# A change to a kernel

A Trainium2 kernel in raw Bass. Each change is traced through the code before it is run; then its result is given, and at the end why.

## The inputs

From the reference program:

~~~python
D_MODEL = 1024
BATCH = 1
SEQ = 256
DEPTH = 1
HEAD_DIM = 64
N_DIFF_HEADS = D_MODEL // 2 // (2 * HEAD_DIM)
DIFF_WIDTH = N_DIFF_HEADS * 2 * HEAD_DIM
N_DIL_HEADS = D_MODEL // 2 // HEAD_DIM
DIL_WIDTH = N_DIL_HEADS * HEAD_DIM
MIX_WIDTH = DIFF_WIDTH + DIL_WIDTH
DIL_PATTERNS = ((128, 1), (512, 4), (2048, 16))
N_BUCKETS = 32
REL_MAX_DIST = 1024
Q_BLOCK = 128
N_EXPERTS = 16
EC_K = 2
D_FF = 256 * ((8 * D_MODEL // 3 + 255) // 256)
NORM_EPS = 1e-6
SUBLN_EPS = 1e-5
NEG = -1e30
DEPTH_2 = 2
GRID_W = 64
CTX_LEN = 256
N_MIXERS = 3
ROPE_THETA = 10000.0
LN_EPS = 1e-5
RMS_EPS = 1e-6
D_FF_2 = 4 * D_MODEL
MLA_HEADS = 8
MLA_Q_RANK = 512
MLA_KV_RANK = 256
MLA_NOPE = 128
MLA_ROPE = 64
MLA_V = 128
NA_HEADS = 16
NA_HEAD_DIM = D_MODEL // NA_HEADS
NA_WIN_ROWS = 8
NA_WIN_COLS = 16
GQA_HEAD_DIM = 128
GQA_Q_HEADS = D_MODEL // GQA_HEAD_DIM
GQA_KV_HEADS = GQA_Q_HEADS // 4
GQA_GROUP = GQA_Q_HEADS // GQA_KV_HEADS
_drawn_inputs = setup_inputs
def setup_inputs(seed=0):
    out = dict(first_inputs(seed))
    for name, value in second_inputs(seed + 1).items():
        if name != "x":
            out[name + "_2"] = value
    return out
def setup_inputs(seed=0):
    import zlib
    import numpy as np
    out = dict(_drawn_inputs(seed))
    spreads = {}
    factors = {'lam_q1': 3.134,
     'lam_q2': 8.0,
     'subln_g': 4.225,
     'norm2_g': 3.586,
     'norm_f_g': 2.85,
     'mla_q_norm_2': 8.0,
     'mla_kv_norm_2': 8.0,
     'na_b_qkv_2': 8.0,
     'na_rpb_2': 8.0}
    for name, (base, spread) in spreads.items():
        noise = np.random.default_rng([zlib.crc32(name.encode()), seed]).standard_normal(out[name].shape)
        drawn = base * np.exp(spread * noise) if base else spread * noise
        out[name] = __import__('jax').numpy.asarray(drawn.astype(out[name].dtype))
    for name, factor in factors.items():
        out[name] = (out[name] * factor).astype(out[name].dtype)
    return out
~~~

## The kernel

This version passes the check below. Parts that the changes do not touch are left out, as marked.

~~~python
from contextlib import ExitStack
import numpy as np
import concourse.bass as bass
from concourse import mybir
F32 = mybir.dt.float32
ALU = mybir.AluOpType
ACT = mybir.ActivationFunctionType
AX = mybir.AxisListType
P = 128
D = 1024
KC = D // P
S = 256
NT = S // P
# ... lines 14 to 18 left out
CAP = 2 * S // N_EXPERTS
# ... lines 20 to 27 left out
ALPHA = 4.0 ** 0.25
NEG = -1e30
SLOTS, SLOT = 8, 3072
# ... lines 31 to 37 left out
def shape_constants():
# ... lines 39 to 49 left out
    for n, table in enumerate((np.cos(ang) * MLA_SCALE, np.sin(ang) * MLA_SCALE, np.cos(ang), np.sin(ang))):
# ... lines 51 to 64 left out
        self.sem, self.names, self.done = sem, list(names), 0
# ... lines 66 to 69 left out
    def at(self, name):
        return self.names.index(name) + 1
class Count:
    def __init__(self, sem):
        self.sem, self.n = sem, 0
    def take(self, k):
        self.n += k
        return self.n - k
# ... lines 78 to 80 left out
def build(nc, A):
    ctx = ExitStack()
    with nc.Block(no_gpsimd_drain=True) as block, ctx:
        def sem(name):
            return ctx.enter_context(nc.semaphore(name))
        def sb(name, shape, on=None):
            return (on or ctx).enter_context(nc.sbuf_tensor(name, [P] + list(shape), F32))
        ps = ctx.enter_context(nc.psum_tensor("ps", [P, 8, 512], F32))
        ring = sb("ring", [SLOTS, SLOT])
# ... lines 90 to 101 left out
        ident = cst[:, C_ID:C_ID + P]
        flip = cst[:, C_FLIP:C_FLIP + P]
        slot_loaded = [sem(f"slot{i}_loaded") for i in range(SLOTS)]
        job_done = Count(sem("job_done"))
        job_act = Count(sem("job_act_evac"))
        job_dve = Count(sem("job_dve_evac"))
        score_done = Count(sem("score_done"))
        max_done = Count(sem("max_done"))
        exp_done = Count(sem("exp_done"))
        probT_done = Count(sem("probT_done"))
        probT_sb = Count(sem("probT_sb"))
        pv_done = Count(sem("pv_done"))
        out_done = Count(sem("out_done"))
        ada_done = Count(sem("ada_done"))
        mlp_used = Count(sem("mlp_piece_used"))
        turned_sums = Count(sem("mlp_turned_sums"))
# ... lines 118 to 123 stand in the diff
        loads = [0] * SLOTS
        arrival = {}
        fed = [0]
        def plan(src, cols):
            n = len(pieces)
            pieces.append((src, cols))
            loads[n % SLOTS] += 1
            arrival[n] = 16 * loads[n % SLOTS]
            return n
        class Loop:
            def __init__(self, srcs, turns):
                assert len(srcs) % SLOTS == 0
                self.srcs, self.turns, self.n0, self.used = srcs, turns, len(pieces), {}
                for i in range(len(srcs) * turns):
                    if i < SLOTS:
                        plan(*srcs[i](0))
                    else:
                        loads[len(pieces) % SLOTS] += 1
                        arrival[len(pieces)] = 16 * loads[len(pieces) % SLOTS]
                        pieces.append(None)
            def arrived(self, pe, m, i):
                pe.wait_ge(slot_loaded[(self.n0 + i) % SLOTS], m * (16 * len(self.srcs) // SLOTS) + arrival[self.n0 + i])
                return self.n0 + i
            def uses(self, i, s, value, per_turn):
                self.used[i] = (s, value, per_turn)
            def end(self):
                n = len(self.srcs)
                for i in range(n - SLOTS, n):
                    s, value, per = self.used[i]
                    released[self.n0 + n * (self.turns - 1) + i] = (s, value + (self.turns - 1) * per)
            def feed(self, sp):
                assert fed[0] == self.n0 + SLOTS, (fed[0], self.n0)
                n = len(self.srcs)
                def load(m, i, after, turn):
                    s, value, per = self.used[after]
                    src, cols = self.srcs[i](m)
                    dst = slot(self.n0 + i, cols)
                    if len(src.shape) == 3:
                        dst = dst.rearrange("p (k f) -> p k f", k=src.shape[1])
                    sp.wait_ge(s, turn * per + value)
                    sp.dma_start(dst, src).then_inc(slot_loaded[(self.n0 + i) % SLOTS], 16)
                with sp.Fori(0, self.turns - 1) as m:
                    for i in range(SLOTS, n):
                        load(m, i, i - SLOTS, m)
                    for i in range(SLOTS):
                        load(m + 1, i, n - SLOTS + i, m)
                for i in range(SLOTS, n):
                    load(self.turns - 1, i, i - SLOTS, self.turns - 1)
                fed[0] = self.n0 + n * self.turns
        def slot(n, cols):
            return ring[:, n % SLOTS, 0:cols]
        def feed(sp, limit=None):
            while fed[0] < len(pieces) and (limit is None or fed[0] < limit):
                n = fed[0]
                if pieces[n] is None or (n >= SLOTS and n - SLOTS not in released):
                    return
                if n >= SLOTS:
                    sp.wait_ge(*released[n - SLOTS])
                src, cols = pieces[n]
                dst = slot(n, cols)
                if len(src.shape) == 3:
                    dst = dst.rearrange("p (k f) -> p k f", k=src.shape[1])
                sp.dma_start(dst, src).then_inc(slot_loaded[n % SLOTS], 16)
                fed[0] += 1
        def arrived(pe, n):
            pe.wait_ge(slot_loaded[n % SLOTS], arrival[n])
        class Run:
            def __init__(self, jobs, banks=(0, 1, 2, 3)):
                self.jobs, self.banks = jobs, banks
                self.base = job_done.take(len(jobs))
                self.pos, self.count = [], {"act": 0, "dve": 0}
                self.first = {"act": job_act.take(sum(j.on == "act" for j in jobs)),
                              "dve": job_dve.take(sum(j.on == "dve" for j in jobs))}
# ... lines 197 to 199 left out
            def out_of(self, eng, i):
                j = self.jobs[i]
                s = job_act if j.on == "act" else job_dve
                eng.wait_ge(s.sem, self.first[j.on] + self.pos[i])
            def finished(self, eng):
                for on, s in (("act", job_act), ("dve", job_dve)):
                    if self.count[on]:
                        eng.wait_ge(s.sem, self.first[on] + self.count[on])
            def pe(self, pe, lo=0, hi=None):
                seen = set()
                for i, j in list(enumerate(self.jobs))[lo:hi]:
# ... lines 211 to 213 left out
                    for (rows, lo, hi), lhsT, rhs, start, stop, tr, piece in j.mms:
                        if piece is not None and piece not in seen:
                            arrived(pe, piece)
# ... lines 217 to 222 left out
                    for piece in j.last_of:
                        released[piece] = (job_done.sem, self.base + i + 1)
            def ev(self, eng, on, lo=0, hi=None):
                for i, j in list(enumerate(self.jobs))[lo:hi]:
# ... lines 227 to 230 left out
        class Pass(Run):
            def __init__(self, jobs, banks, per, used=None):
                super().__init__(jobs, banks)
                self.per, self.used = per, used
            def part(self, i):
                w = 512 // self.per
                return ps[:, self.banks[i // self.per], w * (i % self.per):w * (i % self.per) + w]
            def pe(self, pe, free=None, beside=None, lo=0, hi=None):
                depth = len(self.jobs[0].mms)
                for k in range(depth)[lo:hi]:
                    if beside is not None:
                        beside(k)
                    for i, j in enumerate(self.jobs):
# ... lines 244 to 246 left out
                        if i == 0:
                            arrived(pe, piece)
                        last = nc.tensor.matmul(self.part(i), lhsT, rhs, start=(k == 0 and i % self.per == 0),
                                                stop=(k == depth - 1), skip_group_check=True)
                        if k == depth - 1:
                            last.then_inc(job_done.sem, 1)
                    if self.used is not None:
                        if k < depth - 1:
                            last.then_inc(self.used, 1)
                            released[piece] = (self.used, k + 1)
                        else:
                            released[piece] = (job_done.sem, self.base + len(self.jobs))
            def ev(self, eng, on):
                for i, j in enumerate(self.jobs):
                    if j.on == on:
                        eng.wait_ge(job_done.sem, self.base + (i // self.per + 1) * self.per)
                        j.evac(self.part(i)).then_inc((job_act if on == "act" else job_dve).sem, 1)
        class Turned(Pass):
            def __init__(self, y, dst, scale, bias, banks=(0, 1, 2, 3)):
                jobs = []
                for c in range(KC):
                    ev, on = turn(c // 2, dst(c), scale(c), bias(c))
# ... lines 269 to 271 left out
            def pe(self, pe, normed):
                for t in range(NT):
                    normed(pe, t)
                    for c in range(KC):
                        last = nc.tensor.transpose(self.part(c)[:, t * P:t * P + P], self.y[:, t, c * P:(c + 1) * P], ident)
# ... lines 277 to 292 left out
        def turn(i, out, scale=None, bias=None, cols=None):
# ... lines 294 to 296 left out
        def transposes(n, src, dst, scale=None, bias=None):
            jobs = []
            for c in range(n):
                mms = [((P, t * P, t * P + P), src(t, c), ident, True, True, True, None) for t in range(NT)]
                ev, on = turn(c, dst(c), scale and scale(c), bias and bias(c), S)
# ... lines 302 to 305 left out
        class Attention:
            def __init__(self, name, units, probs, probsT, fill=None, bank=0):
# ... lines 308 to 310 left out
                self.b = {k: c.take(n) for k, c in (("s", score_done), ("m", max_done), ("e", exp_done),
# ... lines 312 to 319 left out
            def pe_units(self, pe):
                def scores(u):
                    if u >= 2:
                        pe.wait_ge(exp_done.sem, self.b["e"] + u - 1)
                    for lo, hi, lhsT, rhs, start, stop in self.units[u]["scores"]:
                        last = nc.tensor.matmul(ps[:, self.bank + u % 2, lo:hi], lhsT, rhs, start=start, stop=stop,
                                                skip_group_check=True)
# ... lines 327 to 382 left out
            def dve_units(self, dve, own, tally):
# ... lines 384 to 391 left out
                def results(u):
# ... lines 393 to 395 left out
                    for t in range(unit["nt"]):
                        out = unit["out"](t)
                        o = 256 * (u % 2) + t * P
                        part = ps[:, self.bank + 3, o:o + out.shape[1]]
# ... lines 400 to 406 left out
                for u, unit in enumerate(self.units):
# ... lines 408 to 415 left out
                    sums = small[:, 8 + 2 * (u % 4):8 + 2 * (u % 4) + nt]
# ... lines 417 to 419 left out
                    nc.vector.reciprocal(inv, sums).then_inc(own, 1)
                    tally[0] += 1
                    dve.wait_ge(own, tally[0])
                    if unit.get("minus") is not None:
                        nc.vector.tensor_scalar(inv, inv, unit["minus"], None, ALU.mult).then_inc(own, 1)
# ... lines 425 to 430 left out
        class PairAttention:
# ... lines 432 to 443 left out
            def pe(self, pe):
                last_u = len(self.units) - 1
                def scores(u):
                    if u >= 2:
                        pe.wait_ge(self.top, 2 * (u - 1))
                    for b, lo, hi, lhsT, rhs, start, stop in self.units[u]["scores"]:
                        last = nc.tensor.matmul(ps[:, 2 * (u % 2) + b, lo:hi], lhsT, rhs, start=start, stop=stop,
                                                skip_group_check=True)
# ... lines 452 to 523 left out
        class FirstAttention:
# ... lines 525 to 598 left out
            def dve(self, dve):
                n = len(self.units)
                for u in range(n + 1):
# ... lines 602 to 617 left out
                    if unit["lam"] is not None:
                        second = self.columns(2, u, 2, 2)
                        link(dve, nc.vector.tensor_scalar(second, second, unit["lam"], None, ALU.mult))
                    for b in range(2):
                        for t in range(NT):
                            part = self.probs[u % 3][:, b, t * S:t * S + S]
# ... lines 624 to 635 left out
        dve_own = sem("dve_own")
        dve_count = [0]
        def link(dve, ins):
            dve_count[0] += 1
            ins.then_inc(dve_own, 1)
            dve.wait_ge(dve_own, dve_count[0])
# ... lines 642 to 664 left out
        def ln_dve(dve, acts, dves, y, gain, shift, stats, which=""):
# ... lines 666 to 686 left out
        def ln_norm(dve, acts, dves, y, stats, t):
# ... lines 688 to 692 left out
            nc.vector.tensor_scalar(y[:, t, :], y[:, t, :], stats[:, t, 12:13], small[:, 42 + t:43 + t],
                                    ALU.subtract, ALU.mult).then_inc(dves.sem, dves(f"ln_done{t}"))
# ... lines 695 to 701 left out
        def fold_ln(dve, fold, kind, ln_layer, layer, which):
            gain = vcol[:, V_LN + 32 * kind + 8 * ln_layer:V_LN + 32 * kind + 8 * ln_layer + 8]
# ... lines 704 to 709 left out
        def ln_act(act, acts, dves, which=""):
# ... lines 711 to 719 left out
        def ada_piece(pe, layer, i, base, bank0, first=0, last_k=KC - 1):
# ... lines 721 to 728 left out
            released[n] = (ada_done.sem, base + i + 1)
# ... lines 730 to 774 left out
        first = ExitStack()
        h = sb("h", [NT, D], first)
        hT = sb("hT", [KC, S], first)
        early = ExitStack()
# ... lines 779 to 783 left out
        parts = sb("table_parts", [2, 512], early)
# ... lines 785 to 790 left out
        a1 = Steps(sem("p1_act"), ["sq0", "sd", "h1", "silu", "lam"])
# ... lines 792 to 828 left out
        def _(pe):
# ... lines 830 to 833 left out
            pe.wait_ge(a1.sem, a1.at("h1"))
# ... lines 835 to 867 left out
        def _(act):
# ... lines 869 to 891 left out
            nc.scalar.activation(h[:, 1, :], x[:, 1, :], ACT.Identity, scale=small[:, 1:2]).then_inc(a1.sem, a1("h1"))
# ... lines 893 to 1024 left out
        GROUPS = D_FF2 // (2 * P)
# ... lines 1026 to 1065 left out
        LATE = 3
        def plan_mlp(layer):
            ids = {(1, 0): plan(*mlp_piece(layer, 1, 0))}
# ... lines 1069 to 1082 left out
        gate_loaded = Count(sem("gates_loaded"))
# ... lines 1084 to 1089 left out
        def load_gate(eng, n, gate):
            eng.wait_ge(gate_stored, 32 if n < 2 else 64)
            eng.dma_start(gate[:, :], gate_rows[n:n + 1, :].partition_broadcast(P).rearrange("q o d -> q (o d)"))\
               .then_inc(gate_loaded.sem, 16)
# ... lines 1094 to 1109 left out
        v2 = Steps(sem("p2_dve"), ["row3", "subvar", "sub", "mod", "var", "h", "lmax", "aff", "slot", "sel"])
# ... lines 1111 to 1113 left out
        def out_jobs():
            jobs = []
            for t in range(NT):
                for half in range(2):
                    mms = [((P, 0, 512), hT[:, k, t * P:(t + 1) * P], sq_at(id_out, k, 512 * half, 512 * half + 512),
                            k == 0, k == KC - 1, False, id_out[k][0]) for k in range(KC)]
                    part = x[:, t, 512 * half:512 * half + 512]
# ... lines 1121 to 1138 left out
        def gathered(bank):
            gain = vcol[:, V_N2:V_N2 + KC].rearrange("p (c o) -> p c o", o=1).to_broadcast([P, KC, CAP])
# ... lines 1141 to 1143 left out
        def _(pe):
# ... lines 1145 to 1167 left out
            pe.wait_ge(v2.sem, v2.at("slot"))
# ... lines 1169 to 1197 left out
        def _(dve):
# ... lines 1199 to 1216 left out
            for i in (1, 4):
                part = modc[:, 0, 8 * i:8 * i + 8, :]
# ... lines 1219 to 1248 left out
            nc.vector.tensor_scalar(work[0:16, :], affT[0:16, :], -1.0, None, ALU.add).then_inc(v2.sem, v2("slot"))
# ... lines 1250 to 1258 left out
        def one_plus(dve, i):
            part = modc[:, 1, 8 * i:8 * i + 8, :]
            link(dve, nc.vector.tensor_scalar(part, part, 1.0, None, ALU.add))
        ln_loaded = Count(sem("ln_loaded"))
        streams = (x, cx)
        def modulated(layer, which, s, dst, off=0):
# ... lines 1265 to 1267 left out
        def gate_jobs(layer, which, s, gB, on=None):
# ... lines 1269 to 1280 left out
        def gated(bank, part, gate):
            link(nc.vector, nc.vector.tensor_tensor(bank, bank, gate, ALU.mult))
            return nc.vector.scalar_tensor_tensor(part, part, ALPHA, bank, ALU.mult, ALU.add)
        def square_jobs(oT, where, s, gB):
            jobs = []
            for t in range(NT):
                for half in range(2):
                    mms = [((P, 0, 512), oT[:, k, t * P:(t + 1) * P], sq_at(where, k, 512 * half, 512 * half + 512),
                            k == 0, k == KC - 1, False, where[k][0]) for k in range(KC)]
                    part = streams[s][:, t, 512 * half:512 * half + 512]
                    gate = gB[:, 512 * half:512 * half + 512]
# ... lines 1292 to 1479 left out
        gB = view(buf["qpe"], 1, D)[:, 0, :]
# ... lines 1481 to 1506 left out
        for t in range(NT):
            for half in range(2):
                mms = [((P, 0, 512), buf["hT"][:, k, t * P:(t + 1) * P], ctx_w("nv", k, 512 * half, 512), k == 0, k == KC - 1,
                        False, ids_c[f"nv{k // 2}"]) for k in range(KC)]
                def ev(bank, t=t, half=half):
                    part = slice(512 * half, 512 * half + 512)
# ... lines 1513 to 1526 left out
        def expert_pe(pe, e, piece, used, between):
            pe.wait_ge(xe_ready, e + 1)
            pe.wait_ge(e_add, e + 1)
            for i in range(2 * KC):
# ... lines 1531 to 1535 left out
                for j in range(4):
                    two = w[:, :, 16 + 2 * min(j, 2):18 + 2 * min(j, 2)]
# ... lines 1538 to 1597 left out
        def expert_dve(dve, e, beside=None):
            for n, (lo, hi, gate, up) in enumerate(((0, 512, ps[:, 0, :], ps[:, 1, :]),
                                                    (512, 768, ps[:, 2, 0:256], ps[:, 2, 256:512]))):
                part = eg[:, lo:hi]
                dve.wait_ge(e_exp, e * 2 + (n + 1))
                nc.vector.tensor_scalar(part, part, 1.0, None, ALU.add).then_inc(e_own, 1)
                dve.wait_ge(e_own, e * 6 + (3 * n + 1))
                nc.vector.reciprocal(part, part).then_inc(e_own, 1)
                dve.wait_ge(e_own, e * 6 + (3 * n + 2))
                nc.vector.tensor_tensor(part, gate, part, ALU.mult).then_inc(e_own, 1)
                dve.wait_ge(e_own, e * 6 + (3 * n + 3))
                nc.vector.tensor_tensor(part, up, part, ALU.mult).then_inc(e_h, 1)
# ... lines 1610 to 1624 left out
        def _(pe):
# ... lines 1626 to 1688 left out
            def straight(e):
# ... lines 1690 to 1692 left out
                def used(i):
# ... lines 1694 to 1697 left out
            with pe.Fori(0, PAIRS) as m:
                for d in range(2):
                    def piece(i):
                        return slot(pairs.arrived(pe, m, pair_at[d, i]), SLOT)
                    def used(i):
                        pairs.uses(pair_at[d, i], moe_used, (LEAD + d) * PIECES + i + 1, 2 * PIECES)
                    def mlp_part(i):
# ... lines 1705 to 1716 left out
                        else:
                            pe.wait_ge(c_square, m * 4 + (2 * d + g + 1))
                            w2 = slot(n, 2 * D).rearrange("p (k f) -> p k f", k=2)
# ... lines 1720 to 1738 left out
        def _(pool):
            run_g.finished(pool)
            nc.gpsimd.memset(own[:, :, :], 0.0).then_inc(gathered_out, 1)
            with pool.Fori(0, N_EXPERTS) as e:
# ... lines 1743 to 1747 left out
                for t in range(NT):
                    mine = own[:, t, 0:CAP].rearrange("p (o s) -> p o s", o=1).to_broadcast([P, 4, CAP])
                    gate = own[:, t, CAP:CAP + 1].rearrange("p (o s) -> p o s", o=1).to_broadcast([P, 4, CAP])
                    last = nc.gpsimd.tensor_tensor(weighed[:, t, :, :], mine, gate, ALU.mult)
# ... lines 1752 to 1795 left out
        def _(dve):
# ... lines 1797 to 1836 left out
            for t in range(NT):
                for half in range(2):
                    last = gated(ps[:, CB[2 * t + half], :], cx[:, t, 512 * half:512 * half + 512],
                                 gB[:, 512 * half:512 * half + 512])
# ... lines 1841 to 1850 left out
        first.close()
        second = ExitStack()
        gB = sb("gB", [D], second)
        lnb = sb("lnb", [2, D], second)
        stats = sb("stats", [NT, 14], second)
        ada_rows = sb("ada_rows", [2, ADA_W], second)
        fold = sb("fold", [2, KC], second)
        af, vf = Steps(sem("pf_act"), rms_names(NT)), Steps(sem("pf_dve"), ["var", "x0", "x1"])
        @block.scalar
        def _(act):
            act.wait_ge(e_add, N_EXPERTS + 1)
            act.dma_start(lnb[:, 0, :], A["norm_f_g"].partition_broadcast(P)).then_inc(ln_loaded.sem, 16)
            ln_loaded.take(16)
            rms_act(act, af, vf, [x[:, t, :] for t in range(NT)], gB, 0)
# ... lines 1865 to 1875 left out
        def mixer_end(name, layer, s, att, o, oT, where, before=None, beside=None, lnb_free=None):
# ... lines 1877 to 1879 left out
            run_w = Run(square_jobs(oT, where, s, gB), (4, 5, 6, 7))
            a, v = Steps(sem(f"{name}_act"), ["pre", "ln_sd0", "ln_sd1"]), Steps(sem(f"{name}_dve"), ln_names())
            gate_at = gate_loaded.n
# ... lines 1883 to 1910 left out
            def _(dve):
# ... lines 1912 to 1917 left out
                fold_ln(dve, fold, 0, layer, layer, 3)
                dve.wait_ge(gate_loaded.sem, gate_at)
                for t in range(NT):
                    for half in range(2):
                        i = 2 * t + half
                        run_w.ev(dve, "dve", i, i + 1)
                        run_w.out_of(dve, i)
                        last = ln_stats(dve, x, stats, t, half)
                    link(dve, last)
                    ln_norm(dve, a, v, x, stats, t)
            def banks_free(eng):
                run_w.finished(eng)
            def normed(eng, t):
                eng.wait_ge(v.sem, v.at(f"ln_done{t}"))
            return banks_free, normed
        def mlp(name, layer, s, ids, banks_free, input_normed, prefetch=None, beside=None, tail=None, finish=None):
# ... lines 1934 to 1940 stand in the diff
            run_t = Turned(x, lambda c: hT[:, c, :], lambda c: fold[:, 0, c:c + 1], lambda c: fold[:, 1, c:c + 1])
# ... lines 1942 to 1949 stand in the diff
            T = {i + 1: tokens[:, i, :, :] for i in range(4)}
            def weights(g):
# ... lines 1952 to 2015 stand in the diff
            def _(sp):
                feed(sp)
            @block.scalar
            def _(act):
                load_gate(act, 2 * layer + 1, gB)
                if prefetch:
                    prefetch(act)
                run_t.ev(act, "act")
                act.wait_ge(v.sem, v.at("gain"))
                load_ln(act, 2, layer, lnb)
                ln_root(act, a, v, 0)
                ln_root(act, a, v, 1)
            @block.vector
# ... lines 2029 to 2087 stand in the diff
                    if beside and t == NT - 1:
                        beside.dve_rest(dve)
                    if finish:
                        dve.wait_ge(ln_loaded.sem, ln_loaded.n)
                        dve.wait_ge(v.sem, v.at(f"ln_done{t}"))
                        finish(dve, t)
            st.close()
            def normed(eng, t):
                eng.wait_ge(v.sem, v.at(f"ln_done{t}"))
            return normed
        st = ExitStack()
        buf = {k: sb(f"x_{k}", shape, st) for k, shape in
               {"hT": [KC, S], "qT": [MLA_HEADS, S], "cq": [NT, Q_RANK], "ckv": [NT, KV_RANK + ROPE], "kpe": [NT, 2 * ROPE],
                "cqT": [4, S], "ckvT": [2, S], "qpe": [NT, 512], "qpeT": [4, S], "kT": [KC, S], "kpeT": [S],
                "va": [NT, D]}.items()}
        lat = LatentAttention(0, ids_x, buf, (0, 1, 2, 3))
        rpb_rows = nc.dram_tensor("rpb_rows", [GRID_W, NA_HEADS * RPB_N], F32).ap()
# ... lines 2105 to 2122 left out
        def _(act):
            lat.act_down(act)
            lat.act_up(act)
            load_gate(act, 0, gB)
# ... lines 2127 to 2154 left out
        banks_free, normed = mixer_end("mla0_end", 0, 0, lat.att, lat.o, buf["qT"], ids_x["o"],
                                       None, second_half)
        st.close()
# ... lines 2158 to 2166 left out
        def table_at(head, lo, n):
            s = head // 2
            return ring[:, s, 2 * D + S + TABLE * (head % 2) + lo:2 * D + S + TABLE * (head % 2) + lo + n]
        class BiasTables:
            def __init__(self):
                self.cleared, self.ready = sem("na_zeros"), sem("na_tables")
            def pool(self, pool):
                banks_free(pool)
                pool.wait_ge(ada_done.sem, ada1_base + 2 * KC)
                for s in range(SLOTS):
                    last = nc.gpsimd.memset(ring[:, s, 2 * D:2 * D + S], 0.0)
                last.then_inc(self.cleared, 1)
                pool.wait_ge(window_loaded, 32)
                for head in range(NA_HEADS):
                    mask = cst[:, C_MASK:C_MASK + GRID_W].rearrange("p (o f) -> p o f", o=1).to_broadcast([P, 6, GRID_W])
# ... lines 2182 to 2185 left out
                last.then_inc(self.ready, 1)
        tables = BiasTables()
        normed = mlp("mlp_x", 0, 0, mlp_x, banks_free, normed, load_window, second_half, tables)
# ... lines 2189 to 2191 left out
        st = ExitStack()
        kT = sb("na_kT", [KC, 2 * S], st)
        va_x = sb("na_v", [NT, D], st)
        va = lambda t: (cx if t < NT else va_x)[:, t % NT, :]
        hT2 = sb("na_hT", [KC, 2 * S], st)
        qT = kTc
        vb = gB
# ... lines 2199 to 2203 left out
        def na_w(which, k, lo, n):
            piece = slot(id_na[which][k // 2], 2 * D)
# ... lines 2206 to 2212 left out
        for n in range(KC):
            mms = [((P, 0, S), na_w(1, k, n * P, P), hT2[:, k, S:2 * S], k == 0, k == KC - 1,
                    False, id_na[1][k // 2]) for k in range(KC)]
            ev, on = turn(n, kT[:, n, S:2 * S], None, vc(V_BQKV + KC + n), S)
# ... lines 2217 to 2260 left out
        for j in range(KC):
            for t in range(NT):
                def table(b, j=j, t=t):
                    zero = ring[:, j, 2 * D:2 * D + S]
# ... lines 2265 to 2289 left out
        def _(dve):
            dve.wait_ge(tables.cleared, 1)
            dve.wait_ge(tables.ready, 1)
            att.dve(dve)
        banks_free, normed = mixer_end("na_end", 1, 0, att, None, oT, id_nao, lnb_free=lambda act: act.wait_ge(na_gain, 1))
# ... lines 2295 to 2330 left out
~~~

## The check

Each version is built for the chip and then run in the instruction-level simulator with its race detector on. The run must end, and the outputs must be finite and agree with the reference within bounds. A version can fail by a data race, a semaphore race, a deadlock, NaN or inf, wrong values, a read of memory that it has not written, or a refusal by the build. The simulator fills memory that was never written with NaN and refuses most reads of bytes that still belong to an earlier tile.

## Change 1, to the kernel above

~~~diff
--- before.py
+++ after.py
@@ -118,6 +118,8 @@
         weight_sums = Count(sem("mlp_weight_sums"))
         first_done = Count(sem("mlp_first_done"))
         combined = Count(sem("mlp_combined"))
+        value_sums = Count(sem("mlp_value_sums"))
+        folded = Count(sem("mlp_folded"))
         square_done = Count(sem("square_done"))
         pieces = []
         released = {}
@@ -1934,7 +1936,9 @@
             st = ExitStack()
             hT = sb(f"{name}_hT", [KC, S], st)
             tokens = sb(f"{name}_tokens", [4, 4, P], st)
-            fourth = sb(f"{name}_fourth", [2, 4, P], st)
+            fourth = sb(f"{name}_fourth", [4, P], st)
+            fourth2 = sb(f"{name}_fourth2", [2, 512], st)
+            h1_sums = sb(f"{name}_h1_sums", [2, 4, P], st)
             parts = sb(f"{name}_parts", [8, P], st)
             h1 = sb(f"{name}_h1", [4, 2, S], st)
             gB = sb(f"{name}_gate", [D], st)
@@ -1942,8 +1946,10 @@
             a, v = Steps(sem(f"{name}_act"), ["ln_sd0", "ln_sd1"]), Steps(sem(f"{name}_dve"), ["gain"] + ln_names())
             used = mlp_used.take(GROUPS - LATE + 3)
             ln1_loaded = ln_loaded.n
-            tsb, wsb, fb, cb, qb = (turned_sums.take(1), weight_sums.take(2 * GROUPS), first_done.take(GROUPS),
-                                    combined.take(GROUPS), square_done.take(GROUPS))
+            SEVEN = GROUPS - LATE
+            tsb, wsb, fb, cb, qb = (turned_sums.take(3), weight_sums.take(3 * GROUPS), first_done.take(2 * GROUPS),
+                                    combined.take(2 * GROUPS), square_done.take(GROUPS))
+            vsb, ob = value_sums.take(SEVEN), folded.take(5)
             upper, lower = slice(0, 4), slice(4, 8)
             here, there = slice(0, P), slice(P, 2 * P)
             H = {"11": hT[:, upper, here], "12": hT[:, upper, there], "21": hT[:, lower, here], "22": hT[:, lower, there]}
@@ -1952,64 +1958,90 @@
                 w = slot(ids[1, g], KC * 2 * P).rearrange("p (k f) -> p k f", k=KC)
                 rest = ring[:, ids[1, g] % SLOTS, KC * 2 * P:SLOT].rearrange("p (i k f) -> p i k f", i=2, k=4)
                 W = {"11": w[:, upper, here], "12": w[:, lower, here], "21": w[:, upper, there], "22": w[:, lower, there]}
-                sums = {1: rest[:, 0, :, :], 2: rest[:, 1, :, :], 3: W["21"], 4: fourth[:, g % 2, :, :]}
+                sums = {1: rest[:, 0, :, :], 2: rest[:, 1, :, :], 3: W["21"], 4: fourth[:, :, :]}
                 return W, sums
+            def value_weights(g):
+                w = slot(ids[2, g], 2 * D).rearrange("p (k f) -> p k f", k=2)
+                rest = ring[:, ids[2, g] % SLOTS, 2 * D:SLOT].rearrange("p (i f) -> p i f", i=2)
+                W = {"11": w[:, 0, 0:512], "12": w[:, 0, 512:1024], "21": w[:, 1, 0:512], "22": w[:, 1, 512:1024]}
+                return W, {1: rest[:, 0, :], 2: rest[:, 1, :], 3: W["12"], 4: fourth2[:, g % 2, :]}
             @block.tensor
             def _(pe):
                 if beside:
                     pe.wait_ge(beside.rows_out, 1)
                 run_t.pe(pe, input_normed)
                 run_t.finished(pe)
-                def first(g):
-                    arrived(pe, ids[1, g])
-                    if g >= 2:
-                        pe.wait_ge(combined.sem, cb + g - 1)
+                def first(g, turn):
                     W, sums = weights(g)
-                    bank = 2 * (g % 2)
-                    for n, (b, at, lhs, rhs) in enumerate(((0, 0, W["11"], H["11"]), (0, 1, W["12"], H["21"]),
-                                                           (1, 2, W["22"], T[4]), (0, 3, sums[3], T[3]),
-                                                           (1, 0, sums[1], T[1]), (0, 2, sums[2], T[2]),
-                                                           (1, 1, sums[4], H["22"]))):
-                        if n == 2 and g == 0:
-                            pe.wait_ge(turned_sums.sem, tsb + 1)
-                        if n == 3:
-                            pe.wait_ge(weight_sums.sem, wsb + 2 * g + 1)
-                        if n == 6:
-                            pe.wait_ge(weight_sums.sem, wsb + 2 * g + 2)
+                    if turn == 0:
+                        arrived(pe, ids[1, g])
+                        if g:
+                            pe.wait_ge(combined.sem, cb + max(2 * g, 1) if g > 1 else cb + 1)
+                        bank, products = 0, ((W["11"], H["11"], 0), (W["12"], H["21"], 0), (sums[3], T[3], 1), (sums[2], T[2], 2))
+                    else:
+                        if g:
+                            pe.wait_ge(combined.sem, cb + 2 * g + 1)
+                        bank, products = (0 if g else 7), ((sums[1], T[1], 2), (sums[4], H["22"], 3), (W["22"], T[4], 3))
+                    for at, (lhs, rhs, ready) in enumerate(products):
+                        if ready:
+                            pe.wait_ge(weight_sums.sem, wsb + 3 * g + ready)
+                            if g == 0:
+                                pe.wait_ge(turned_sums.sem, tsb + ready)
                         for k in range(4):
-                            last = nc.tensor.matmul(ps[:, bank + b, at * P:at * P + P], lhs[:, k, :], rhs[:, k, :],
+                            last = nc.tensor.matmul(ps[:, bank, at * P:at * P + P], lhs[:, k, :], rhs[:, k, :],
                                                     start=(k == 0), stop=(k == 3), skip_group_check=True)
                     last.then_inc(first_done.sem, 1)
-                    released[ids[1, g]] = (first_done.sem, fb + g + 1)
+                    if turn:
+                        released[ids[1, g]] = (first_done.sem, fb + 2 * g + 2)
+                def products(g, turn):
+                    A11, A21, A12, A22 = (h1[:, g % 4, fc, t * P:t * P + P] for fc in range(2) for t in range(NT))
+                    W, sums = value_weights(g)
+                    S1, S2, S3, S4 = (h1_sums[:, g % 2, i, :] for i in range(4))
+                    if turn == 0:
+                        arrived(pe, ids[2, g])
+                        pe.wait_ge(square_done.sem, qb + g + 1)
+                        todo = ((4, A11, W["11"]), (5, A12, W["21"]), (7, S3, sums[3]), (6, S2, sums[2]))
+                    else:
+                        todo = ((1, S1, sums[1]), (2, S4, W["22"]), (3, A22, sums[4]))
+                    for n, (bank, lhsT, rhs) in enumerate(todo):
+                        if turn == 0 and n == 2:
+                            pe.wait_ge(value_sums.sem, vsb + g + 1)
+                        last = nc.tensor.matmul(ps[:, bank, :], lhsT, rhs, start=(g == 0), stop=(g == SEVEN - 1),
+                                                skip_group_check=True)
+                    if turn:
+                        last.then_inc(mlp_used.sem, 1)
+                        released[ids[2, g]] = (mlp_used.sem, used + g + 1)
                 def second(g, t, half):
+                    if (t, half) == (0, 0):
+                        arrived(pe, ids[2, g])
+                        pe.wait_ge(square_done.sem, qb + g + 1)
+                    if g == SEVEN:
+                        pe.wait_ge(folded.sem, ob + 2 * t + half + 1)
                     w2 = slot(ids[2, g], 2 * D).rearrange("p (k f) -> p k f", k=2)
                     for fc in range(2):
                         last = nc.tensor.matmul(ps[:, 4 + 2 * t + half, :], h1[:, g % 4, fc, t * P:(t + 1) * P],
-                                                w2[:, fc, 512 * half:512 * half + 512], start=(g == 0 and fc == 0),
+                                                w2[:, fc, 512 * half:512 * half + 512], start=(g == SEVEN and fc == 0),
                                                 stop=(g == GROUPS - 1 and fc == 1), skip_group_check=True)
                     return last
-                early = GROUPS - LATE
-                first(0)
+                banks_free(pe)
+                first(0, 0)
+                first(0, 1)
                 for g in range(GROUPS):
-                    if g + 1 < GROUPS:
-                        first(g + 1)
-                    arrived(pe, ids[2, g])
-                    pe.wait_ge(square_done.sem, qb + g + 1)
-                    if g == 0:
-                        banks_free(pe)
-                    for t in range(NT if g < early else 1):
-                        for half in range(2):
-                            last = second(g, t, half)
-                    if g < early:
-                        last.then_inc(mlp_used.sem, 1)
-                        released[ids[2, g]] = (mlp_used.sem, used + g + 1)
+                    for turn in range(2):
+                        if g + 1 < GROUPS:
+                            first(g + 1, turn)
+                        if g < SEVEN:
+                            products(g, turn)
+                        else:
+                            last = second(g, 0, turn)
                 last.then_inc(mlp_used.sem, 1)
                 for half in range(2):
-                    for g in range(early, GROUPS):
+                    for g in range(SEVEN, GROUPS):
                         last = second(g, 1, half)
                     last.then_inc(mlp_used.sem, 1)
-                for g in range(early, GROUPS):
-                    released[ids[2, g]] = (mlp_used.sem, used + early + 3)
+                for g in range(SEVEN, GROUPS):
+                    released[ids[2, g]] = (mlp_used.sem, used + SEVEN + 3)
+                pe.wait_ge(folded.sem, ob + 5)
                 if beside:
                     beside.pe_rest(pe)
             @block.sync
@@ -2029,59 +2061,125 @@
             def _(dve):
                 run_t.ev(dve, "dve")
                 run_t.finished(dve)
-                nc.vector.tensor_tensor(T[1], H["12"], H["11"], ALU.subtract)
-                link(dve, nc.vector.tensor_tensor(T[3], H["22"], H["12"], ALU.subtract))
-                link(dve, nc.vector.tensor_tensor(T[2], H["22"], T[1], ALU.subtract))
-                nc.vector.tensor_tensor(T[4], H["21"], T[2], ALU.subtract).then_inc(turned_sums.sem, 1)
-                def add_weights(g):
+                def minus(out, a, b):
+                    return nc.vector.tensor_tensor(out, a, b, ALU.subtract)
+                def plus(out, a, b):
+                    return nc.vector.tensor_tensor(out, a, b, ALU.add)
+                def first_sums(g):
                     arrived(dve, ids[1, g])
-                    if g >= 2:
-                        dve.wait_ge(first_done.sem, fb + g - 1)
                     W, sums = weights(g)
-                    nc.vector.tensor_tensor(sums[1], W["21"], W["22"], ALU.add)
-                    link(dve, nc.vector.tensor_tensor(sums[3], W["11"], W["21"], ALU.subtract))
-                    nc.vector.tensor_tensor(sums[2], sums[1], W["11"], ALU.subtract).then_inc(weight_sums.sem, 1)
-                    dve.wait_ge(weight_sums.sem, wsb + 2 * g + 1)
-                    nc.vector.tensor_tensor(sums[4], W["12"], sums[2], ALU.subtract).then_inc(weight_sums.sem, 1)
-                def combine(g):
-                    b0, b1 = ps[:, 2 * (g % 2), :], ps[:, 2 * (g % 2) + 1, :]
-                    def two(y):
-                        return y.rearrange("p (i s) -> p i s", i=2)
-                    def both(y):
-                        return y.rearrange("p (i s) -> p i s", i=1).to_broadcast([P, 2, P])
-                    dve.wait_ge(first_done.sem, fb + g + 1)
-                    link(dve, nc.vector.tensor_copy(parts[:, 7, :], b0[:, 0:P]))
-                    link(dve, nc.vector.tensor_tensor(parts[:, 0:7:6, :], two(b0[:, P:3 * P]), both(parts[:, 7, :]), ALU.add))
-                    link(dve, nc.vector.tensor_tensor(parts[:, 5, :], parts[:, 6, :], b0[:, 3 * P:4 * P], ALU.add))
-                    link(dve, nc.vector.tensor_tensor(parts[:, 3:5, :], parts[:, 5:7, :], both(b1[:, 0:P]), ALU.add))
-                    nc.vector.tensor_tensor(parts[:, 1:3, :], parts[:, 4:6, :], two(b1[:, P:3 * P]), ALU.add)\
-                      .then_inc(combined.sem, 1)
-                    dve.wait_ge(combined.sem, cb + g + 1)
+                    plus(sums[1], W["21"], W["22"])
+                    minus(sums[3], W["11"], W["21"]).then_inc(weight_sums.sem, 1)
+                def second_sum(g):
+                    W, sums = weights(g)
+                    dve.wait_ge(weight_sums.sem, wsb + 3 * g + 1)
+                    minus(sums[2], sums[1], W["11"]).then_inc(weight_sums.sem, 1)
+                def last_sum(g):
+                    W, sums = weights(g)
+                    dve.wait_ge(weight_sums.sem, wsb + 3 * g + 2)
+                    minus(sums[4], W["12"], sums[2]).then_inc(weight_sums.sem, 1)
+                def two(y):
+                    return y.rearrange("p (i s) -> p i s", i=2)
+                def both(y):
+                    return y.rearrange("p (i s) -> p i s", i=1).to_broadcast([P, 2, P])
+                def combine_first(g):
+                    b = ps[:, 0, :]
+                    dve.wait_ge(first_done.sem, fb + 2 * g + 1)
+                    link(dve, nc.vector.tensor_copy(parts[:, 7, :], b[:, 0:P]))
+                    plus(parts[:, 6, :], parts[:, 7, :], b[:, 3 * P:4 * P])
+                    link(dve, plus(parts[:, 0, :], parts[:, 7, :], b[:, P:2 * P]))
+                    plus(parts[:, 5, :], parts[:, 6, :], b[:, 2 * P:3 * P]).then_inc(combined.sem, 1)
+                def combine_rest(g):
+                    b = ps[:, 0 if g else 7, :]
+                    dve.wait_ge(first_done.sem, fb + 2 * g + 2)
+                    dve.wait_ge(combined.sem, cb + 2 * g + 1)
+                    link(dve, plus(parts[:, 3:5, :], parts[:, 5:7, :], both(b[:, 0:P])))
+                    plus(parts[:, 1:3, :], parts[:, 4:6, :], two(b[:, P:3 * P])).then_inc(combined.sem, 1)
+                    dve.wait_ge(combined.sem, cb + 2 * g + 2)
                     if g >= 4:
                         dve.wait_ge(mlp_used.sem, used + g - 3)
                     c = parts[:, 0:4, :].rearrange("p i s -> p (i s)")
                     nc.vector.scalar_tensor_tensor(h1[:, g % 4, :, :].rearrange("p a b -> p (a b)"), c, 0.0, c, ALU.max, ALU.mult)\
                       .then_inc(square_done.sem, 1)
-                add_weights(0)
+                def value_operands(g):
+                    if g >= 2:
+                        dve.wait_ge(mlp_used.sem, used + g - 1)
+                    dve.wait_ge(square_done.sem, qb + g + 1)
+                    A11, A21, A12, A22 = (h1[:, g % 4, fc, t * P:t * P + P] for fc in range(2) for t in range(NT))
+                    S1, S2, S3, S4 = (h1_sums[:, g % 2, i, :] for i in range(4))
+                    plus(S1, A21, A22)
+                    link(dve, minus(S3, A11, A21))
+                    link(dve, minus(S2, S1, A11))
+                    minus(S4, A12, S2)
+                    arrived(dve, ids[2, g])
+                    W, sums = value_weights(g)
+                    minus(sums[1], W["12"], W["11"])
+                    link(dve, minus(sums[3], W["22"], W["12"]))
+                    link(dve, minus(sums[2], W["22"], sums[1]))
+                    minus(sums[4], W["21"], sums[2]).then_inc(value_sums.sem, 1)
+                a_part, b_part = fourth2[:, 0, :], fourth2[:, 1, :]
+                def update(y, t, half):
+                    part, gate = x[:, t, 512 * half:512 * half + 512], gB[:, 512 * half:512 * half + 512]
+                    link(dve, nc.vector.tensor_tensor(y, y, gate, ALU.mult))
+                    return nc.vector.scalar_tensor_tensor(part, part, ALPHA, y, ALU.mult, ALU.add)
+                def fold_first():
+                    dve.wait_ge(mlp_used.sem, used + SEVEN)
+                    dve.wait_ge(v.sem, v.at("gain"))
+                    dve.wait_ge(gate_loaded.sem, gate_loaded.n)
+                    nc.vector.tensor_copy(a_part, ps[:, 4, :]).then_inc(folded.sem, 1)
+                    dve.wait_ge(folded.sem, ob + 1)
+                    plus(b_part, a_part, ps[:, 5, :]).then_inc(folded.sem, 1)
+                    dve.wait_ge(folded.sem, ob + 2)
+                    link(dve, update(b_part, 0, 0))
+                    plus(a_part, a_part, ps[:, 6, :]).then_inc(folded.sem, 1)
+                    dve.wait_ge(folded.sem, ob + 3)
+                    plus(b_part, a_part, ps[:, 7, :]).then_inc(folded.sem, 1)
+                def fold_rest():
+                    dve.wait_ge(folded.sem, ob + 4)
+                    link(dve, plus(a_part, a_part, ps[:, 1, :]))
+                    link(dve, plus(a_part, a_part, ps[:, 2, :]))
+                    link(dve, update(a_part, 0, 1))
+                    link(dve, plus(a_part, b_part, ps[:, 1, :]))
+                    link(dve, update(a_part, 1, 1))
+                    link(dve, plus(b_part, b_part, ps[:, 3, :]))
+                    update(b_part, 1, 0).then_inc(folded.sem, 1)
+                minus(T[1], H["12"], H["11"])
+                minus(T[3], H["22"], H["12"]).then_inc(turned_sums.sem, 1)
+                first_sums(0)
+                dve.wait_ge(turned_sums.sem, tsb + 1)
+                minus(T[2], H["22"], T[1]).then_inc(turned_sums.sem, 1)
+                second_sum(0)
+                dve.wait_ge(turned_sums.sem, tsb + 2)
+                minus(T[4], H["21"], T[2]).then_inc(turned_sums.sem, 1)
+                last_sum(0)
                 if tail:
                     fold_ln(dve, fold, 1, layer, layer + 1, 0)
                 for g in range(GROUPS):
+                    combine_first(g)
                     if g + 1 < GROUPS:
-                        add_weights(g + 1)
-                    combine(g)
+                        first_sums(g + 1)
+                        second_sum(g + 1)
+                    if g == SEVEN + 1:
+                        fold_rest()
+                    combine_rest(g)
+                    if g < SEVEN:
+                        value_operands(g)
+                    if g + 1 < GROUPS:
+                        last_sum(g + 1)
+                    if g == SEVEN:
+                        fold_first()
                     if g == GROUPS // 2:
                         dve.wait_ge(ln_loaded.sem, ln1_loaded)
                         for t in range(NT):
                             last = ln_gain(dve, x, t)
                         last.then_inc(v.sem, v("gain"))
-                dve.wait_ge(v.sem, v.at("gain"))
+                dve.wait_ge(folded.sem, ob + 5)
                 for t in range(NT):
-                    if t == 0:
-                        dve.wait_ge(gate_loaded.sem, gate_loaded.n)
                     for half in range(2):
-                        dve.wait_ge(mlp_used.sem, used + GROUPS - LATE + 1 + (1 + half) * t)
-                        link(dve, gated(ps[:, 4 + 2 * t + half, :], x[:, t, 512 * half:512 * half + 512],
-                                        gB[:, 512 * half:512 * half + 512]))
+                        dve.wait_ge(mlp_used.sem, used + SEVEN + 1 + (1 + half) * t)
+                        bank, part = ps[:, 4 + 2 * t + half, :], x[:, t, 512 * half:512 * half + 512]
+                        link(dve, nc.vector.tensor_tensor(bank, bank, gB[:, 512 * half:512 * half + 512], ALU.mult))
+                        link(dve, plus(part, part, bank))
                         last = ln_stats(dve, x, stats, t, half)
                     link(dve, last)
                     ln_norm(dve, a, v, x, stats, t)
~~~

### Trace

1. Diff in order.
- Hunk 1: two new counters, `value_sums` and `folded`.
- Hunk 2: `fourth` shrinks to [4,P]; `fourth2` [2,512] and `h1_sums` [2,4,P] are new.
- Hunk 3: `SEVEN` = 13 (16 groups, LATE 3); `turned_sums` takes 3, `weight_sums` 48, `first_done` and `combined` 32 each, `value_sums` 13, `folded` 5.
- Hunk 4 (PE): `first` splits into two turns, in bank 0 (bank 7 for g=0, turn 1). New `products` accumulates seven products in banks 1 to 7 for g<13; `second` serves only g=13..15. `value_weights` uses columns 2048:3072 of the W2 slots.
- Hunk 5 (DVE): split sums and combines, `value_operands`, `fold_first`, `fold_rest`, and a final update that adds to x.

2. Algebra of the first product. Turn 0 columns are P1, P2, P7 (`sums[3]`,`T[3]`) and P6 (`sums[2]`,`T[2]`). `parts` 7=P1, 6=P1+P6, 0=P1+P2, and 5 = `parts[:, 6, :]` plus columns 2P:3P = U3. Turn 1 columns are P5, P3, P4. `parts` 3:5 = (U3, U2)+P5, so 3=C22 and 4=U4. `parts` 1:3 = (U4+P3, U3+P4) = C12, C21. Slots 0:4 hold C11, C12, C21, C22, as the square expects. Correct.

3. Algebra of the second. `A11, A21, A12, A22` unpack in (fc,t) order (0,0),(0,1),(1,0),(1,1), so the first index is the token block. S and T follow the same Winograd form, with T4 = W21-T2, so P4 is added. Banks: 4=P1, 5=P2, 7=P7, 6=P6, 1=P5, 2=P3, 3=P4. Fold: b=P1+P2 goes to (0,0); a=P1+P6; b=a+P7; a+P5+P3 goes to (0,1); b+P5 goes to (1,1); b+P4 goes to (1,0). All four match. `update` scales x by ALPHA once per part, and the final loop does only `plus(part, part, bank)` after the gate multiply. Correct.

4. Does PE overwrite bank 0 before it is read? `first(1,0)` waits `cb + 1`, raised by the last op of `combine_first(0)`; its earlier reads precede it on the strict FIFO. `first(1,1)` waits cb+3, which is `combine_first(1)`. `first(2,0)` waits cb+4, `combine_rest(1)`. `first(15,0)` waits cb+30, `combine_rest(14)`. The counts agree.

5. Bank 7 holds `first(0,1)` and then P7. `products(0,0)` waits `square_done` qb+1; that square follows `combine_rest(0)`, which read bank 7. Banks 4-7 are also freed by `banks_free(pe)`, moved ahead of `first(0,0)`. Banks 1-3 last held `run_t`, and `run_t.finished(pe)` comes first. Each value product fills a whole bank with `start=(g == 0)`, so no open group shares a zero region. In bank 0 each group of four k finishes before the next start; by the Trainium skill's PSUM page a start clears bits, not data.

6. Semaphores at group 0. T1 and T3 raise turned 1; `first_sums(0)` raises weight 1; T2 waits turned 1 and raises 2; `second_sum` raises weight 2; T4 raises 3; `last_sum` raises weight 3. PE takes T3 at 1, T2 at 2, T1 at 2, and `sums[4]` and T4 at 3. Every operand has its producer.

7. Deadlock, middle trip g=5. PE: `first(6,0)` needs weights 19 and 20 and combined 12; `products(5,0)` needs square 6 and value 6; `first(6,1)` needs combined 13 and weight 21; then `products(5,1)`. DVE: `combine_first(5)` needs first_done 11 (PE trip 4), then weights 19 and 20; `combine_rest(5)` needs first_done 12 (PE trip 4) and raises combined 12; the square needs mlp_used 2; `value_operands(5)` needs mlp_used 4, from `products(3,1)`; `last_sum(6)`; `combine_first(6)` needs `first(6,0)`. No wait points forward.

8. The seam at 13. PE trip 12 ends with `products(12,1)`, raising mlp_used to 13. DVE trip 13 runs `combine_first`, `first_sums(14)`, `second_sum(14)`, `combine_rest(13)`, `last_sum(14)`, then `fold_first` waiting for 13. PE trip 13: `first(14,0)` needs combined 28; `second(13,0,0)` needs folded 1, after bank 4 was copied; `first(14,1)` needs combined 29, from `combine_first(14)` after `fold_first`, which itself never waits on `second`. Closed.

9. Banks 4 to 7 get `second(13)` with start after folded 1, 2, 3, 4, each raised by the very read of that bank. `fold_rest` reads banks 1-3 in DVE trip 14, when PE touches only bank 0 and 4-7. `pe_rest` waits folded 5. Increments: four plus one equals the five taken. mlp_used reaches 14, 15, 16, matching the final waits and the take of 16.

10. Single-buffered `fourth`: `last_sum(g+1)` overwrites it after `combine_rest(g)` waited first_done 2g+2, which follows the PE read. `fourth2` and `h1_sums` alternate by g%2 under `used + g - 1`, raised by products(g-2). `a_part`/`b_part` reuse `fourth2` after mlp_used 13. For h1, trip g waits products(g-4); at 15 the count is 12.

11. W2 in place: `sums[3]` overwrites W12 after `sums[1]` read it. PE reads only W11 and W21 before its value_sums wait at n == 2; W22 is never modified. The extra columns 2048:3072 are written after `arrived(dve, ids[2, g])`, so the slot's former piece was released; the next DMA waits mlp_used, which follows PE's use and thus DVE's.

12. Could the pool's ring memset at columns 2D:2D+S meet the new W2 extras? Its ordering point, `ada_done` at `ada1_base + 2 * KC`, depends on lines left out. The W1 extras occupy the same columns and are read until `first(15,1)`, later in PE order than `products(12,1)`; an order that covers those covers the new extras in PE order, which slots W1 uses not being printed.

13. Same-engine dependences. The VectorE page says a read right after a write is unsafe without a semaphore. `parts` 6 then 5 has a linked op between; S1 then S2 has link(S3); S4 follows link(S2); `sums[1]`, `sums[2]` and `sums[4]` follow links; the combine_rest and square ops wait on combined; `update` links its product. `fold_rest` links each step. In the final loop the multiply and add are both linked before `ln_stats`.

14. Legality. The PSUM page allows VectorE one PSUM tensor input: each new op has at most one. Matmul widths are 128 or 512. `x` is folded only after `gain`, and gB after `gate_loaded`. The inner name `products` in `first` is a local tuple and harmless.

15. Space: -2 +4 +4 = +6 KiB per partition while an MLP is live. The MLP's own buffers come to 42 KiB, against 54.5 KiB for the `x_` buffers of the attention stage; the full total cannot be formed from printed lines. Two more semaphores likewise.

16. Forecast: a pass. The riskiest new access is `second(13)` restarting banks 4-7 while the fold drains them, closed by `pe.wait_ge(folded.sem, ob + 2 * t + half + 1)`. The remaining doubt is the unseen space total and the pool's ordering.

Verdict before the run: it passes the check (chance of passing: 85 in 100).

### Result

The version passed the check.

## Why change 1 passed

A near version failed with a data race:

~~~text
RaceCondition: Single-core race (core 0)
WRITE(mlp_x_fourth2) without proper synchronization with prior op READ(mlp_x_fourth2) which is DVE instruction #1030, but this WRITE is only synchronized with DVE instructions through #1029.
Prior Instruction I-8992 : DVE TensorScalarPtr wait:S[dve_own]>=213 out=[dt.float32@x_set+512:[[2048, 128], [1, 512]]] in=[dt.float32@x_set+512:[[2048, 128], [1, 512]], 1.4142135623730951, dt.float32@mlp_x_fourth2_set:[[1024, 128], [1, 512]]] op0=AluOpType.mult reverse0=False op1=AluOpType.add reverse1=False apply_transpose=False is_tensor_scalar_addr=False is_scalar_tensor_tensor=True is_tensor_tensor_scan=False negate_second_output=False 
[cut]
~~~

From that version to this one:

~~~diff
--- before.py
+++ after.py
@@ -2131,5 +2131,5 @@
                     plus(b_part, a_part, ps[:, 5, :]).then_inc(folded.sem, 1)
                     dve.wait_ge(folded.sem, ob + 2)
-                    update(b_part, 0, 0)
+                    link(dve, update(b_part, 0, 0))
                     plus(a_part, a_part, ps[:, 6, :]).then_inc(folded.sem, 1)
                     dve.wait_ge(folded.sem, ob + 3)
@@ -2139,7 +2139,7 @@
                     link(dve, plus(a_part, a_part, ps[:, 1, :]))
                     link(dve, plus(a_part, a_part, ps[:, 2, :]))
-                    update(a_part, 0, 1)
+                    link(dve, update(a_part, 0, 1))
                     link(dve, plus(a_part, b_part, ps[:, 1, :]))
-                    update(a_part, 1, 1)
+                    link(dve, update(a_part, 1, 1))
                     link(dve, plus(b_part, b_part, ps[:, 3, :]))
                     update(b_part, 1, 0).then_inc(folded.sem, 1)
~~~

The easiest break is the scratch pair `a_part`, `b_part`, reused with overwrites in `fold_rest`. `link(dve, update(a_part, 0, 1))` makes the engine wait until the scalar_tensor_tensor has read `a_part`, before `plus(a_part, b_part, ps[:, 1, :])` overwrites it.

The near version dropped that link. Its message names a prior read of `mlp_x_fourth2` at offset 0, which is `a_part`, with output at `x_set+512`, which is t = 0, half = 1: `update(a_part, 0, 1)`. The write was synchronized only through #1029, and the read is #1030. The link inside `update` covers only the gate multiply. The unsynchronized write is the `plus` that follows: it is the next write of the tile, and every later one comes after the wait on its link.

The message asks that a write to bytes that an earlier DVE instruction reads come after a wait covering that instruction. The check does not ask this of every such pair: it accepts `link(dve, minus(sums[3], W["22"], W["12"]))`, which overwrites W12 in place right after `sums[1]` reads it. The other two links added are likely not needed for this pair. After `update(b_part, 0, 0)`, the wait for `ob + 3` is met by a later DVE op. After `update(a_part, 1, 1)`, nothing in `fold_rest` writes `a_part` again (neither variant run).

The rest holds: the bank 4 to 7 restarts wait for `folded` 1 to 4, and bank 0 reuse waits on `combined`.

The trace in hindsight. The forecast was right. Step 13 decided it with "`fold_rest` links each step", but it argued only from a read after a write; the near version's fault is a write after a read. Step 16 ranked the `second(13)` restart riskiest, elsewhere.

Step 13 is false in "`sums[1]`, `sums[2]` and `sums[4]` follow links": in `value_operands`, `sums[1]` follows the unlinked `minus(S4, A12, S2)`; only `sums[2]` and `sums[4]` follow links. It reads neither S4 nor its result.

Step 11's "after `sums[1]` read it" has no link between the two ops; the run accepts it, without settling the chip.

Steps 12 and 15 rested on left-out lines; the pass settles the pool ordering for this check, and the space and semaphore totals.

To carry over. When scratch halves are reused in a chain of VectorE ops, check that each overwrite waits for the completion of the last reader or of a later op, and not only for the op before that reader.
